# A change to a kernel

A Trainium2 kernel in raw Bass. Each change is traced through the code before it is run; then its result is given, and at the end why.

## The inputs

From the reference program:

~~~python
D_MODEL = 1024
BATCH = 1
SEQ = 512
DEPTH = 2
HEAD_DIM = 64
HEADS_A = 8
VDIM_A = 2 * HEAD_DIM
WIDTH_A = HEADS_A * VDIM_A
DILATED_GROUPS = ((128, 1), (512, 4), (2048, 16))
N_GROUPS_B = 3
HEADS_PER_GROUP_B = 4
HEADS_B = N_GROUPS_B * HEADS_PER_GROUP_B
WIDTH_B = HEADS_PER_GROUP_B * HEAD_DIM
D_FF = 4 * D_MODEL
ROPE_THETA = 500000.0
ROT_FRACTION = 4
Q_BLOCK = 128
EPS = 1e-6
NEG_INF = -1e30
Q_A_COLS = HEADS_A * 2 * HEAD_DIM
K_A_COLS = HEADS_A * 2 * HEAD_DIM
V_A_COLS = HEADS_A * VDIM_A
QKV_B_COLS = HEADS_B * HEAD_DIM
GATE_COLS = 2 * D_MODEL
IN_COLS = Q_A_COLS + K_A_COLS + V_A_COLS + 3 * QKV_B_COLS + GATE_COLS
IN_SPLITS = (
    Q_A_COLS,
    Q_A_COLS + K_A_COLS,
    Q_A_COLS + K_A_COLS + V_A_COLS,
    Q_A_COLS + K_A_COLS + V_A_COLS + QKV_B_COLS,
    Q_A_COLS + K_A_COLS + V_A_COLS + 2 * QKV_B_COLS,
    Q_A_COLS + K_A_COLS + V_A_COLS + 3 * QKV_B_COLS,
)
DEPTH_2 = 1
GRID_W = 64
CTX_LEN = 256
N_MOD = 6
MLA_HEADS = 4
MLA_NOPE = 128
def setup_inputs(seed=0):
    out = dict(first_inputs(seed))
    for name, value in second_inputs(seed + 1).items():
        if name != "x":
            out[name + "_2"] = value
    return out
def setup_inputs(seed=0):
    import zlib
    import numpy as np
    out = dict(_drawn_inputs(seed))
    spreads = {}
    factors = {'norm_mix_g': 8.0,
     'norm_mlp_g': 2.691,
     'qk_gain_a': 8.0,
     'lambda_a': 8.0,
     'subln_g_a': 8.0,
     'qk_gain_b': 8.0,
     'gate_bias': 8.0,
     'ctx_2': 6.885,
     'c_ctx_2': 3.566,
     'b_ada_2': 8.0,
     'g_norm1_2': 32.764,
     'g_cq_2': 47.748,
     'w_uq_2': 4.277,
     'g_ckv_2': 56.733,
     'g_qn_2': 42.21,
     'g_kn_2': 45.189,
     'conv_qk_2': 21.878,
     'b_igate_2': 64.0,
     'b_fgate_2': 4.682,
     'g_mlstm_2': 64.0,
     'g_norm2_2': 64.0}
    for name, (base, spread) in spreads.items():
        noise = np.random.default_rng([zlib.crc32(name.encode()), seed]).standard_normal(out[name].shape)
        drawn = base * np.exp(spread * noise) if base else spread * noise
        out[name] = __import__('jax').numpy.asarray(drawn.astype(out[name].dtype))
    for name, factor in factors.items():
        out[name] = (out[name] * factor).astype(out[name].dtype)
    return out
~~~

## The kernel

This version passes the check below. Parts that the changes do not touch are left out, as marked.

~~~python
from contextlib import ExitStack, contextmanager
import numpy as np
import concourse.bass as bass
from concourse import mybir
F32 = mybir.dt.float32
F32R = mybir.dt.float32r
I32 = mybir.dt.int32
U32 = mybir.dt.uint32
BF16 = mybir.dt.bfloat16
ACT = mybir.ActivationFunctionType
ALU = mybir.AluOpType
X = mybir.AxisListType.X
P = 128
D = 1024
KB = D // P
T = 512
TB = T // P
CTX = 256
TA = CTX + T
# ... lines 20 to 22 left out
FF = 4096
FB = FF // P
# ... lines 25 to 27 left out
BANK = 512
# ... lines 29 to 43 left out
PEER_HEADS = 8
# ... lines 45 to 66 left out
        sems = [ctx.enter_context(nc.semaphore(n)) for n in names]
# ... lines 68 to 72 left out
def bank(ps, i, n=BANK):
    return ps[:, i * BANK:i * BANK + n]
def refine(step, dve, y, sums, scale, work):
    step(dve.tensor_tensor(work, y, y, ALU.mult))
    step(dve.scalar_tensor_tensor(work, sums, EPS / scale, work, ALU.add, ALU.mult))
    step(dve.tensor_scalar(work, work, -0.5 * scale, 1.5, ALU.mult, ALU.add))
    step(dve.tensor_tensor(y, y, work, ALU.mult))
# ... lines 80 to 83 left out
A_FIRST, B_FIRST = 24, 88
A_STEPS, B_STEPS = HEADS_A * TB, 4 * TB
RAWS, SLOTS_W = 3, 5
GATE_UNIT, WB_UNIT, WA_UNIT, OUT_UNIT = 48, 64, 72, 80
GATE_TILE, WB_TILE, WA_TILE, OUT_TILE, TILES = 48, 64, 66, 74, 82
# ... lines 89 to 117 left out
    def at(name, offset, *shape, dt=F32):
        return nc.alloc_sbuf_tensor_at(name, [P, *shape], dt, offset=base + offset)
    K = 1024
    V = Named()
    V.raw = at("mix_raw", 32 * K, RAWS, D)
    V.w = at("mix_w", 44 * K, 2, SLOTS_W, D, dt=F32R)
    V.oa = at("mix_oa", 84 * K, KB, T)
    V.y = [at("mix_y_high", 84 * K, KB, T, dt=F32R), at("mix_y_low", 156 * K, KB, T, dt=F32R)]
    V.aq, V.ak, V.av, V.bq, V.bk, V.bv = ([at(f"mix_{n}{i}", (100 + 24 * i + o) * K, *shape) for i in range(2)]
                                          for n, o, shape in (("aq", 0, (4, T)), ("ak", 8, (4, T)), ("av", 16, (TB, T)),
                                                              ("bq", 0, (3, T)), ("bk", 6, (3, T)),
                                                              ("bv", 12, (TB, 3 * P))))
    V.mask = at("mix_mask", 118 * K, TB, W_B, dt=BF16)
    gates = [at("mix_gate0", 100 * K, 9, T), at("mix_gate1", 142 * K, 3, T), at("mix_gate2", 124 * K, 4, T)]
    V.gate = [gates[0][:, m] for m in range(9)] + [gates[1][:, m] for m in range(3)] + [gates[2][:, m] for m in range(4)]
    V.ob = at("mix_ob", 148 * K, 2, 2, T, dt=F32R)
    V.pa, V.wa, V.waT = at("mix_pa", 156 * K, 2, 2, T), at("mix_wa", 164 * K, 2, T), at("mix_waT", 168 * K, 2, T)
    V.sb, V.pb, V.pbT = at("mix_sb", 156 * K, 2, W_B), at("mix_pb", 162 * K, 2, W_B), at("mix_pbT", 168 * K, 2, W_B)
    V.sq = at("mix_sq", 174 * K, T)
    V.qn = at("mix_qn", 176 * K, 2, T)
    V.o = at("mix_o", 180 * K, 2, TB, P)
# ... lines 139 to 142 left out
    V.small = {}
    for name, n in names:
        V.small[name] = at(f"mix_{name}", spot, n)
        spot += (4 * n + 31) // 32 * 32
    return V
def mix_stage(nc, M, V, d, layer):
    s = V.small
    names = ([f"raw_here{n}" for n in range(RAWS)] +
# ... lines 151 to 166 stand in the diff
        def width(i):
            return 3 * P * 2 if 24 <= i < GATE_TILE else D
# ... lines 169 to 180 left out
        def _(sp):
            for i in range(TILES):
# ... lines 183 to 193 left out
                sp.dma_start(V.raw[:, i % RAWS, 0:width(i)], src).then_inc(raw_here[i % RAWS], 16)
        @block.gpsimd
        def _(pool):
            for i in LATE:
                n = width(i)
# ... lines 199 to 204 stand in the diff
            qk_back = {}
            def group(u, k):
                kind, _, _, b = unit_kind(u)
                if k == 0 and u >= 2:
                    pe.wait_ge(freed[u % 2], u // 2)
# ... lines 210 to 381 left out
            for m in range(KB):
                u = OUT_UNIT + m
                pe.wait_ge(freed[u % 2], u // 2)
                i = OUT_TILE + m
                pe.wait_ge(*lo_count(i))
                for k in range(KB):
                    if m == 0:
                        pe.wait_ge(y_ready, k + 1)
                    for n, (x, y) in enumerate(PASSES):
# ... lines 391 to 400 stand in the diff
                was = i - SLOTS_W
                if was >= 0:
                    if was >= GATE_TILE:
                        act.wait_ge(unit_done, was + 1 if was < WB_TILE else (WB_UNIT + 4 * (was - WB_TILE) + 4
                                                                              if was < WA_TILE else was + 7))
# ... lines 406 to 409 left out
                act.copy(V.w[:, HI, i % SLOTS_W, 0:n], V.raw[:, i % RAWS, 0:n]).then_inc(hi_done, 1)
            def unit_first(u):
                kind, part, which, b = unit_kind(u)
                act.wait_ge(unit_done, u + 1)
                if kind == "G":
# ... lines 415 to 418 left out
                    act.activation(V.gate[which], proj(u), ACT.Identity,
                                   bias=M.gate_bias[:, (which + 8) % 16:(which + 8) % 16 + 1]).then_inc(freed[u % 2], 1)
# ... lines 421 to 442 left out
            def unit_back(u):
# ... lines 444 to 451 left out
                act.activation(dst[:, :, b * P:(b + 1) * P],
                               M.ps[:, SIX:SIX + n * P].rearrange("p (c t) -> p c t", c=n), ACT.Identity,
                               scale=gain).then_inc(turned_back, 1)
# ... lines 455 to 508 left out
            for j in range(HALVES + 1):
# ... lines 510 to 512 left out
                if not odd:
# ... lines 514 to 516 left out
                    if j >= A_FIRST + 12 and (j - A_FIRST - 12) % 8 == 0 and (j - A_FIRST - 12) // 8 < HEADS_A:
                        h = (j - A_FIRST - 12) // 8
                        act.wait_ge(o_turned, h + 1)
                        act.activation(V.oa[:, h], bank(M.ps, 6), ACT.Identity,
                                       scale=M.subln[:, 0:1]).then_inc(turned_back, 1)
# ... lines 522 to 559 left out
            for k in range(KB):
                act.copy(M.H[:, HI, k], V.oa[:, k]).then_inc(oa_high, 1)
            high(WB_TILE + SLOTS_W)
            for m in range(KB, 2 * KB):
                act.wait_ge(freed[m % 2], (GATE_UNIT + m) // 2 + 1)
                step(act.activation(V.gate[m], V.gate[m], ACT.Sigmoid))
                act.sem_inc(opened, 1)
            high(WB_TILE + 1 + SLOTS_W)
            for m in range(KB):
                high(WA_TILE + SLOTS_W + m)
                act.wait_ge(mixed, m + 1)
# ... lines 571 to 576 stand in the diff
            def low(i):
                if i in LATE:
                    return
                n = width(i)
                dve.wait_ge(hi_done, i + 1)
# ... lines 582 to 723 left out
            for m in range(KB):
# ... lines 725 to 730 left out
                if m >= 2:
                    dve.wait_ge(y_ready, m - 1)
                elif m == 0:
                    dve.wait_ge(qk_turned, qk_count(GATE_UNIT))
                dve.tensor_tensor(V.qn[:, m % 2], V.gate[KB + m], V.gate[m], ALU.add).then_inc(mixed, 1)
                dve.wait_ge(y_high, m + 1)
                dve.tensor_tensor(V.y[LO][:, m], V.qn[:, m % 2], V.y[HI][:, m], ALU.subtract).then_inc(y_ready, 1)
            for m in range(KB):
                u = OUT_UNIT + m
                dve.wait_ge(unit_done, u + 1)
                dve.scalar_tensor_tensor(M.x[:, m], proj(u), M.mod[:, 2 * KB + m, 0:1], M.x[:, m], ALU.mult,
# ... lines 742 to 751 stand in the diff
            block, squares, summed, root, scaled, high, ready, act_done, dve_done, sq_used):
        @block.scalar
# ... lines 754 to 765 stand in the diff
                act.activation(M.H[:, HI, k], tmp[:, k % 2], ACT.Identity, bias=shift_col[:, k:k + 1],
# ... lines 767 to 782 stand in the diff
                dve.tensor_tensor(tmp[:, k % 2], M.x[:, k], rstd[:, :], ALU.mult).then_inc(scaled, 1)
                dve.wait_ge(scaled, k + 1)
                step(dve.tensor_scalar(raw[:, k % 2], tmp[:, k % 2], M.gs[:, k:k + 1], shift_col[:, k:k + 1],
# ... lines 786 to 802 stand in the diff
                sp.dma_start(E.raw_u[:, j], u_tiles[first * G + g * G + j]).then_inc(u_here[j], 16)
            def next_u(g, j):
                sp.wait_ge(u_ready, g * G + (j + 1))
                load_u(g + 1, j)
# ... lines 807 to 812 stand in the diff
                next_u(g, 2)
# ... lines 814 to 817 left out
                sp.dma_start(E.raw_v, v_tiles[first + g + 1]).then_inc(v_here, 16)
            next_u(GROUPS - 2, 2)
            next_u(GROUPS - 2, 3)
            sp.wait_ge(v_ready, (GROUPS - 1) * G)
            sp.dma_start(E.raw_v, v_tiles[first + (GROUPS - 1)]).then_inc(v_here, 16)
        def side_tile(j):
            return side.tiles[:, j]
# ... lines 825 to 839 stand in the diff
            dve.wait_ge(side.rows_here, 16 * len(side.rows))
            dve.wait_ge(side.here[j], g * (KB // slots * 16) + 16 * (m // slots + 1))
            tile = side_tile(j)
            for c, cond in enumerate(side.conds):
                to = tile
                if c + 1 < len(side.conds):
                    to = side.product[:, :]
                step(dve.tensor_tensor_reduce(to, tile, cond, 1.0, 0.0, ALU.mult, ALU.add,
                                              accum_out=side.sums[:, c, m:m + 1]))
            dve.sem_inc(side_used, 1)
# ... lines 850 to 861 left out
        def downs(pe, g):
            pe.wait_ge(v_ready, g * G + G)
            pe.wait_ge(coef_ready, g * G + 2 * G)
            for m in range(KB):
# ... lines 866 to 870 left out
                last.then_inc(v_done, 1)
        @block.tensor
        def _(pe):
            pe.sem_inc(u_done, G)
            pe.sem_inc(v_done, KB)
            ups(pe, 0)
            with pe.Fori(0, GROUPS - 1) as g:
# ... lines 878 to 883 stand in the diff
            act.sem_inc(activated, G)
# ... lines 885 to 889 left out
            def high_down(g):
                act.wait_ge(v_done, g * KB + KB)
                for j in range(G):
                    act.wait_ge(scaled, g * G + (j + 1))
# ... lines 894 to 913 left out
            with act.Fori(0, GROUPS - 2) as g:
                high_down(g)
                activations(g + 1, True)
                step.again()
# ... lines 918 to 923 stand in the diff
            dve.sem_inc(added, 4)
            dve.sem_inc(coef_ready, G)
# ... lines 926 to 929 left out
            def low_down(g):
                for j in range(G):
                    dve.wait_ge(coef_high, g * G + (j + 1))
# ... lines 933 to 969 left out
def setup_stage(nc, M, d, base):
    def at(name, offset, *shape, dt=F32):
        return nc.alloc_sbuf_tensor_at(name, [P, *shape], dt, offset=base + 1024 * offset)
    SLOTS = 8
    SUMS = 48
    ring, rows, opened = at("set_ring", 0, SLOTS, D), at("set_rows", 32, 3, D), at("set_open", 44, 3, D)
# ... lines 976 to 1047 left out
    def col(name):
        at, n = COLS[name]
        return M.cols[:, at:at + n]
# ... lines 1051 to 1088 left out
def split_places(nc, ctx, name, slots):
    def split(part, *shape):
        return ctx.enter_context(nc.sbuf_tensor(f"{name}_{part}", [P, 2, *shape], F32R))
    E = Named()
    E.slots = slots
    E.h, E.u, E.v, E.coef = split("h", KB, T), split("u", slots, D), split("v", 4, D), split("coef", 4, T)
    return E
def mlp_places(nc, base):
    def at(name, offset, *shape, dt=F32):
        return nc.alloc_sbuf_tensor_at(name, [P, *shape], dt, offset=base + 1024 * offset)
    E = Named()
    E.slots = 2
    E.u, E.v, E.coef = (at("mlp_u", 32, 2, E.slots, D, dt=F32R), at("mlp_v", 48, 2, 4, D, dt=F32R),
                        at("mlp_coef", 80, 2, 4, T, dt=F32R))
    E.raw_u, E.raw_v, E.act = at("mlp_raw_u", 96, 4, D), at("mlp_raw_v", 112, 4, D), at("mlp_act", 128, 4, T)
# ... lines 1104 to 1109 stand in the diff
    lam.lam = M.lam
    def col(name):
        at, n = COLS[name]
        return M.cols[:, at:at + n]
    def mod(i):
        return M.mod[:, i * KB:(i + 1) * KB, 0]
    M.norms = []
    V, E = mix_places(nc, base), mlp_places(nc, base)
    E.h = M.H
# ... lines 1119 to 1127 stand in the diff
        else:
            side.w, side.first, side.rows = d["w_ada2"], 0, [M.cond_rows[1], M.cond_rows[2]]
        side.slots = 4
# ... lines 1131 to 1137 stand in the diff
    N = Named()
    N.H = at("h", 0, 2, KB, TA, dt=F32R)
    N.raw, N.w = at("raw", 48, 3, D), at("w", 60, 2, 3, D, dt=F32R)
    N.cq, N.ckv, N.krg = at("cq", 84, 2, T), at("ckv", 88, TA), at("krg", 91, TA)
    N.vx = at("vx", 94, AB, ML_HEADS, P + 1)
    N.og = at("og", 106.5, TB, T)
    N.w_krg, N.raw_krg = at("w_krg", 106.5, 2, KB, 80, dt=F32R), at("raw_krg", 111.5, KB, 80)
# ... lines 1145 to 1155 stand in the diff
    N.bias, N.cells = at("bias", 179, 2, 4, AB, AB), at("cells", 180.25, 2, 64)
    N.tot = at("tot", 180.875, AB)
    N.grow, N.starts = at("grow", 181, T), at("starts", 183, TA)
    N.cols, N.g_qn, N.gcol = at("cols", 186, NCOLS2), at("g_qn", 186.34375, 2), at("gcol", 186.375, 2)
    N.gs_c = at("gs_c", 186.40625, KB)
    N.qn, N.qr, N.kn, N.kr = at("qn", 0, 4, T), at("qr", 8, 4, T), at("kn", 16, 4, TA), at("kr", 28, 4, TA)
    N.vm = at("vm", 40, AB, MLA_HEADS, P)
    N.zero = at("zero", 124.5, P)
    N.a, N.am, N.e = at("a", 52, T), at("am", 54, T), at("e", 56, 2, T)
    N.part = at("part", 60, TB, P)
    N.sqn, N.sqr, N.sqkn, N.sqkr = at("sqn", 62, T), at("sqr", 64, T), at("sqkn", 66, TA), at("sqkr", 69, TA)
    N.hq, N.hk, N.wq, N.wk = at("hq", 72, T), at("hk", 74, TA), at("wq", 77, T), at("wk", 79, TA)
    N.mix = at("mix", 62, 2, KB, T, dt=F32R)
    N.w_mla = at("w_mla", 114.5, 2560)
    N.p, N.pT = at("p", 114.5, 2, TA), at("pT", 120.5, TA)
    N.mask, N.wt = at("mask", 135, 2, T), at("wt", 139, 2, T)
    N.hs = at("hs", 149, 2, TB, P)
    N.cos, N.sin, N.rot = at("cos", 158, TA), at("sin", 161, TA), at("rot", 164, P)
    N.out_raw = at("out_raw", 165, 3, D)
    N.em, N.den = at("em", 177, 2, TB, 4), at("den", 177.25, TB)
    N.ss, N.rs, N.rwork = at("ss", 177.5, TB), at("rs", 177.75, TB), at("rwork", 178, TB)
    N.peak, N.z, N.rz = at("peak", 178.25, 2), at("z", 178.5, 2), at("rz", 178.75, 1)
    N.out_w = [(at("out_hi0", 143, D, dt=F32R), at("out_lo0", 182, D, dt=F32R)),
               (at("out_hi1", 0, D, dt=F32R), at("out_lo1", 4, D, dt=F32R)),
               (at("out_hi2", 8, D, dt=F32R), at("out_lo2", 12, D, dt=F32R))]
    return N
COLUMN_TILES = 15
def columns_stage(nc, M, N, d):
# ... lines 1184 to 1186 left out
        at, n = COLS2[name]
        return N.cols[:, at:at + n]
    def mod(i, c):
        return M.mod[:, i * KB:(i + 1) * KB, c]
# ... lines 1191 to 1194 left out
    def two(first, rows=P):
        return M.ps[0:rows, first * BANK:(first + 2) * BANK].rearrange("p (h n) -> p h n", h=2)[:, :, 0:HALF]
# ... lines 1197 to 1208 stand in the diff
        raw_here = (raw_here0, raw_here1, raw_here2)
        def lo_count(j):
            if j == 3:
                return lo_dve, 1
# ... lines 1213 to 1226 stand in the diff
            for dst, src in ((N.gsel[0], d["gsel"][0]), (N.gsel[1], d["gsel"][1]), (N.gcol, d["gcol"]),
                             (N.starts, d["starts"])):
                sp.dma_start(dst[:, :], src).then_inc(second_here, 16)
            sp.dma_start(N.sel[:, :, :], d["sel"]).then_inc(sel_here, 16)
            for j in range(3, COLUMN_TILES):
                sp.wait_ge(*lo_count(j - 3))
                sp.dma_start(N.raw[:, j % 3], d["w_in2"][j]).then_inc(raw_here[j % 3], 16)
                if j == 7:
                    sp.wait_ge(h_ready, KB)
# ... lines 1236 to 1261 left out
        def _(pe):
# ... lines 1263 to 1266 left out
            def turned(tile, k, spans, stop_inc):
                for at, n, o in spans:
                    last = split_sum(M.ps[:, o:o + n], 3, lambda x: N.w[:, x, tile % 3, k * P:(k + 1) * P],
                                     lambda y: N.H[:, y, k, at:at + n], k == 0, k == KB - 1)
                if stop_inc:
# ... lines 1272 to 1284 stand in the diff
                    if k == 0:
                        pe.wait_ge(*lo_count(j))
                    turned(j, k, [(CTX, T, j * BANK)] if j < 2 else both(2), k == KB - 1)
                if k == 0:
                    pe.wait_ge(lo_pool, 4)
# ... lines 1290 to 1379 left out
        def _(act):
            step = Steps(act, act_done)
            act.preload_act_table_set(LN_EXP)
            def high_tile(j):
                if j >= 3:
# ... lines 1385 to 1403 stand in the diff
                act.wait_ge(scaled, k + 1)
                step(act.activation(N.H[:, HI, k, 0:CTX], N.tmp[:, k % 2, 0:CTX], ACT.Identity, bias=mod(0, 1)[:, k:k + 1],
                                    scale=N.gs_c[:, k:k + 1]))
                step(act.activation(natural(N.H[:, HI, k, CTX:TA]), lat(N.tmp[:, k % 2, CTX:TA]), ACT.Identity,
                                    bias=mod(0, 0)[:, k:k + 1], scale=M.gs[:, k:k + 1]))
                act.sem_inc(high, 1)
# ... lines 1410 to 1460 left out
            for b in range(AB):
                act.wait_ge(v_done, b + 1)
# ... lines 1463 to 1465 left out
            high_tile(14)
            for b in range(TB):
                act.wait_ge(o_done, b + 1)
                act.activation(N.og[:, b], bank(M.ps, O_BANKS[b]), ACT.Sigmoid).then_inc(o_open, 1)
# ... lines 1470 to 1476 stand in the diff
            step(dve.scalar_tensor_tensor(N.gs_c[:, :], mod(1, 1), 1.0, cols("g1"), ALU.add, ALU.mult))
            step(dve.tensor_scalar(N.g_qn[:, :], cols("g_qn"), float((P + 64) ** -0.5), None, ALU.mult))
            dve.wait_ge(root, 1)
            refine(step, dve, N.rstd[:, :], sums, 1.0 / D, N.work[:, :])
            for k in range(KB):
                if k >= 2:
                    dve.wait_ge(high, k - 1)
# ... lines 1484 to 1561 left out
            total = N.cells[:, :, 24:48].rearrange("p w (h b) -> p w h b", h=4)
# ... lines 1563 to 1580 left out
def attend_stage(nc, M, N, d):
    def cols(name):
        at, n = COLS2[name]
# ... lines 1584 to 1586 left out
    def two(first, rows=P):
# ... lines 1588 to 1604 left out
    slots["o", 3] = len(slots)
    def slot_bank(*key):
# ... lines 1607 to 1623 stand in the diff
            for m in range(KB):
                if m >= RING:
                    sp.wait_ge(w_low, m - RING + 1)
                sp.dma_start(N.out_raw[:, m % RING], d["w_out2"][m]).then_inc(raw_here[m % RING], 16)
        @block.gpsimd
        def _(pool):
            pool.memset(N.zero[:, :], 0.0).then_inc(zeroed, 1)
            for m in range(KB):
# ... lines 1632 to 1637 stand in the diff
                r = slots[key]
                if r >= 2:
# ... lines 1640 to 1787 left out
            pe.wait_ge(w_low, 2)
# ... lines 1789 to 1793 left out
            for m in range(2, KB):
                pe.wait_ge(w_low, m + 1)
# ... lines 1796 to 1801 stand in the diff
            act.preload_act_table_set(LN_EXP)
            def decays(c, b):
# ... lines 1804 to 1809 left out
                for a in range(lo // P, hi // P):
                    src = N.am if b == a + 2 else N.a
                    last = act.activation(N.e[:, i % 2, a * P:(a + 1) * P], src[:, a * P:(a + 1) * P], ACT.Exp,
                                          bias=N.bias[:, way, h, a + 2, b:b + 1])
# ... lines 1814 to 1834 left out
            act.activation(N.em[:, :, :, :], N.cells[:, :, 48:64].rearrange("p w (a h) -> p w a h", h=4), ACT.Exp,
                           scale=-1.0).then_inc(em_ready, 1)
# ... lines 1837 to 1863 left out
            def weigh(n):
# ... lines 1865 to 1867 left out
                act.activation(halves(N.p[:, n % 2]), two(0), ACT.Exp, bias=N.peak[:, n % 2:n % 2 + 1],
                               accum_out=N.z[:, n % 2:n % 2 + 1]).then_inc(exped, 1)
            def high_out(m):
                act.wait_ge(raw_here[m % RING], 16 * (m // RING + 1))
# ... lines 1872 to 1877 stand in the diff
                late(n, 0)
# ... lines 1879 to 1883 left out
                act.copy(N.pT[:, :], M.ps[:, 2 * BANK:2 * BANK + TA]).then_inc(turned_back, 1)
# ... lines 1885 to 1892 left out
            high_out(2)
# ... lines 1894 to 1899 stand in the diff
            g_qn, g_kn = N.g_qn, cols("g_kn")
# ... lines 1901 to 1920 left out
            def close_combo(c):
# ... lines 1922 to 1926 left out
                sums = nd[:, :, :, P]
# ... lines 1928 to 1931 left out
                to = N.hs[:, h % 2] if way == 0 else N.part[:, :, :]
# ... lines 1933 to 2027 left out
    def at(name, offset, *shape, dt=F32):
        return nc.alloc_sbuf_tensor_at(f"peer_{name}", [P, *shape], dt, offset=base + int(offset * 1024))
# ... lines 2030 to 2034 left out
    Q.sv, Q.si, Q.at = at("sv", 78, TB, H2, TOPK), at("si", 82, TB, H2, TOPK), at("at", 86, TB, H2, TOPK, dt=U32)
# ... lines 2036 to 2040 left out
    Q.first, Q.z = at("first", 110, TB, H), at("z", 110.25, TB, H)
# ... lines 2042 to 2051 left out
    Q.rows = at("rows", 158, 4, D)
# ... lines 2053 to 2057 left out
    H2, RING = 2 * PEER_HEADS, 3
# ... lines 2059 to 2230 left out
    G, HALF_T = 8, P // 2
# ... lines 2232 to 2287 left out
def experts_stage(nc, M, Q, d, spread_dram, rows_here, out):
    G = 4
    with stage(nc, *[f"u_here{n}" for n in range(4)], *[f"v_here{n}" for n in range(4)], "w_here_even", "w_here_odd",
               "u_high", "u_ready", "v_high", "v_ready", "u_done", "v_done", "activated", "scaled", "coef_high",
               "coef_ready", "rows_used", "own_open", "own_ready", "taken", "turned", "added", "written", "act_done",
               "dve_done") as (block, *sems):
# ... lines 2294 to 2302 left out
                sp.dma_start(Q.raw_u[:, t % 4], d["u_tiles"][t]).then_inc(u_here[t % 4], 16)
# ... lines 2304 to 2306 left out
                sp.dma_start(Q.raw_v[:, t % 4], d["v_tiles"][t // 4][:, t % 4]).then_inc(v_here[t % 4], 16)
# ... lines 2308 to 2419 left out
        def _(dve):
# ... lines 2421 to 2429 left out
            def scale(t):
# ... lines 2431 to 2476 left out
            for m in range(KB):
                dve.wait_ge(turned, m + 1)
                dve.scalar_tensor_tensor(M.x[:, m], bank(M.ps, 6 + m % 2), M.mod[:, 5 * KB + m, 0:1], M.x[:, m], ALU.mult,
                                         ALU.add).then_inc(added, 1)
def block_two(nc, M, d, base, out):
    def mod(i, c=0):
        return M.mod[:, i * KB:(i + 1) * KB, c]
    M.mod = M.mods[2]
    N = two_places(nc, base)
    columns_stage(nc, M, N, d)
# ... lines 2487 to 2493 stand in the diff
    experts_stage(nc, M, Q, d, spread_dram, M.rows_here, out)
def build(nc, d, out):
    with ExitStack() as ctx:
        def sb(name, *shape, dt=F32):
            return ctx.enter_context(nc.sbuf_tensor(name, [P, *shape], dt))
        M = Named()
        M.ps = ctx.enter_context(nc.psum_tensor("ps", [P, 8 * BANK], F32))
        M.side_here = [[ctx.enter_context(nc.semaphore(f"side_here{layer}_{j}")) for j in range(5)]
                       for layer in range(2)]
        M.rows_here = [ctx.enter_context(nc.semaphore(f"rows_here{j}")) for j in range(4)]
        M.x = sb("x", KB, T)
        M.ident, M.ones, M.eps = sb("ident", P), sb("ones", P), sb("eps", 1)
        M.gs, M.g2, M.lam = sb("gs", KB), sb("g2", KB), sb("lam", 2)
        M.cols = sb("cols", NCOLS)
        M.mods = [sb("mod_first", 48, 1), sb("mod_second", 48, 1), sb("mod_third", 48, 2)]
        M.gcol, M.subln, M.nlam, M.gate_bias = sb("gcol", 4), sb("subln_s", 1), sb("nlam", 1), sb("gate_bias_s", 16)
        M.cos16, M.sin16 = sb("cos16", TB, 16), sb("sin16", TB, 16)
        M.CC, M.SS = sb("rope_cos", 4, TB, 16), sb("rope_sin", 4, TB, 16)
        d["mask"] = nc.dram_tensor("mask16", (P, TB, W_B), BF16, kind="Internal").ap()
        M.cond_rows = nc.dram_tensor("cond_rows", (3, P, D), F32, kind="Internal").ap()
        with ExitStack() as first:
            H = first.enter_context(nc.sbuf_tensor("mix_h", [P, 2, KB, T], F32R))
            M.H = H
            base = nc.sbuf_base - 32 * 1024
# ... lines 2518 to 2520 left out
def tiles(w):
# ... lines 2522 to 2578 left out
    L["w_up"] = np.concatenate([tiles(w) for w in a["w_mlp_up"]])
# ... lines 2580 to 2621 left out
    L["u_tiles"] = a["expert_u"][0].reshape(P, NKEYS, KB, P).transpose(1, 3, 2, 0).reshape(NKEYS, P, D)
    L["v_tiles"] = a["expert_v"][0].reshape(P, 32, 4, D).transpose(1, 0, 2, 3)
# ... lines 2624 to 2626 left out
    for base, p in ((0, pos // 64), (32, pos % 64)):
# ... lines 2628 to 2633 left out
    for base in (0, 32):
# ... lines 2635 to 2664 left out
~~~

## The check

Each version is built for the chip and then run in the instruction-level simulator with its race detector on. The run must end, and the outputs must be finite and agree with the reference within bounds. A version can fail by a data race, a semaphore race, a deadlock, NaN or inf, wrong values, a read of memory that it has not written, or a refusal by the build. The simulator fills memory that was never written with NaN and refuses most reads of bytes that still belong to an earlier tile.

## Change 1, to the kernel above

~~~diff
--- before.py
+++ after.py
@@ -151,16 +151,18 @@
              ["hi_done", "lo_dve", "lo_pool", "tile_used", "unit_done", "freed_even", "freed_odd", "squared", "summed",
               "rooted", "roped", "qk_turned", "turned", "o_turned", "ob_turned", "turned_back", "scored", "peaked", "exped",
               "weighed", "valued", "o_taken", "o_squared", "o_ms", "o_rooted", "o_normed", "z_ready", "b_taken", "ob_high",
-              "ob_low", "mask_here", "opened", "oa_high", "oa_low", "mixed", "y_high", "y_ready", "act_done",
-              "dve_done"])
+              "ob_low", "mask_here", "opened", "oa_high", "oa_low", "mixed", "y_high", "y_ready", "sq_made", "sq_added",
+              "act_done", "dve_done"])
     with stage(nc, *names) as (block, *sems):
         raw_here = sems[:RAWS]
         (hi_done, lo_dve, lo_pool, tile_used, unit_done, freed_even, freed_odd, squared, summed,
          rooted, roped, qk_turned, turned, o_turned, ob_turned, turned_back, scored, peaked, exped,
          weighed, valued, o_taken, o_squared, o_ms, o_rooted, o_normed, z_ready, b_taken, ob_high,
-         ob_low, mask_here, opened, oa_high, oa_low, mixed, y_high, y_ready, act_done,
-         dve_done) = sems[RAWS:]
+         ob_low, mask_here, opened, oa_high, oa_low, mixed, y_high, y_ready, sq_made, sq_added,
+         act_done, dve_done) = sems[RAWS:]
         freed = (freed_even, freed_odd)
+        squares = (V.qn[:, 0], V.qn[:, 1], V.sq[:, :])
+        total = V.o[:, 0].rearrange("p b d -> p (b d)")
         def lo_count(i):
             late = sum(1 for t in LATE if t <= i)
             return (lo_pool, late) if i in LATE else (lo_dve, i + 1 - late)
@@ -199,6 +201,7 @@
                 pool.wait_ge(hi_done, i + 1)
                 pool.tensor_tensor(V.w[:, LO, i % SLOTS_W, 0:n], V.raw[:, i % RAWS, 0:n], V.w[:, HI, i % SLOTS_W, 0:n],
                                    ALU.subtract).then_inc(lo_pool, 1)
+            add_squares(pool, squares, total, sq_made, sq_added)
         @block.tensor
         def _(pe):
             back = 0
@@ -391,10 +394,17 @@
                         last = pe.matmul(proj(u), V.w[:, x, i % SLOTS_W, k * P:(k + 1) * P], V.y[y][:, k],
                                          start=k + n == 0, stop=k == KB - 1 and n == 2)
                 last.then_inc(unit_done, 1)
+            sum_squares(pe, M, bank(M.ps, 6), squares, total, sq_made, sq_added)
         @block.scalar
         def _(act):
             step = Steps(act, act_done)
             act.preload_act_table_set(LN_EXP)
+            def square(m):
+                u = OUT_UNIT + m
+                act.wait_ge(freed[u % 2], u // 2 + 1)
+                if m >= 3:
+                    act.wait_ge(sq_added, m - 3 if m > 3 else 1)
+                act.activation(squares[m % 3], M.x[:, m], ACT.Square).then_inc(sq_made, 1)
             def high(i):
                 n = width(i)
                 act.wait_ge(raw_here[i % RAWS], 16 * (i // RAWS + 1))
@@ -571,6 +581,9 @@
                 act.copy(V.y[HI][:, m], V.qn[:, m % 2]).then_inc(y_high, 1)
             for i in range(WA_TILE + SLOTS_W + KB, TILES):
                 high(i)
+                square(i - WA_TILE - SLOTS_W - KB)
+            for m in range(TILES - WA_TILE - SLOTS_W - KB, KB):
+                square(m)
         @block.vector
         def _(dve):
             step = Steps(dve, dve_done)
@@ -742,10 +755,22 @@
                                          ALU.add).then_inc(freed[u % 2], 1)
                 if WA_TILE + SLOTS_W + KB + m < TILES:
                     low(WA_TILE + SLOTS_W + KB + m)
-def split_norm_stage(nc, M, base, g_col, scale_col, shift_col):
+def add_squares(pool, squares, total, sq_made, sq_added):
+    for m in range(1, KB - 1):
+        pool.wait_ge(sq_made, m + 1)
+        if m > 1:
+            pool.wait_ge(sq_added, m - 1)
+        pool.tensor_tensor(total, squares[0] if m == 1 else total, squares[m % 3], ALU.add).then_inc(sq_added, 1)
+def sum_squares(pe, M, out, squares, total, sq_made, sq_added):
+    pe.wait_ge(sq_added, KB - 2)
+    pe.matmul(out, M.ones[:, :], total, start=True, stop=False)
+    pe.wait_ge(sq_made, KB)
+    pe.matmul(out, M.ones[:, :], squares[(KB - 1) % 3], start=False, stop=True)
+def split_norm_stage(nc, M, base, g_col, scale_col, shift_col, summed=None):
     def at(name, offset, *shape):
         return nc.alloc_sbuf_tensor_at(f"{name}_{len(M.norms)}", [P, *shape], F32, offset=base + 1024 * offset)
     M.norms.append(None)
+    sums = bank(M.ps, summed or 0)
     sq, ln, rstd, work, tmp, raw = (at("norm_sq", 156, 2, T), at("norm_ln", 160, T), at("norm_rstd", 162, T),
                                     at("norm_work", 164, T), at("norm_tmp", 166, 2, T), at("norm_raw", 170, 2, T))
     with stage(nc, "squares", "summed", "root", "scaled", "high", "ready", "act_done", "dve_done", "sq_used") as (
@@ -754,12 +779,13 @@
         def _(act):
             step = Steps(act, act_done)
             act.preload_act_table_set(LN_EXP)
-            for k in range(KB):
-                if k >= 2:
-                    act.wait_ge(sq_used, k - 1)
-                act.activation(sq[:, k % 2], M.x[:, k], ACT.Square).then_inc(squares, 1)
-            act.wait_ge(sq_used, KB)
-            step(act.activation(ln[:, :], bank(M.ps, 0), ACT.Ln, bias=M.eps[:, 0:1], scale=1.0 / D))
+            if summed is None:
+                for k in range(KB):
+                    if k >= 2:
+                        act.wait_ge(sq_used, k - 1)
+                    act.activation(sq[:, k % 2], M.x[:, k], ACT.Square).then_inc(squares, 1)
+                act.wait_ge(sq_used, KB)
+            step(act.activation(ln[:, :], sums, ACT.Ln, bias=M.eps[:, 0:1], scale=1.0 / D))
             act.activation(rstd[:, :], ln[:, :], ACT.Exp, scale=-0.5).then_inc(root, 1)
             for k in range(KB):
                 act.wait_ge(scaled, k + 1)
@@ -767,16 +793,16 @@
                                scale=M.gs[:, k:k + 1]).then_inc(high, 1)
         @block.tensor
         def _(pe):
-            for k in range(KB):
-                pe.wait_ge(squares, k + 1)
-                pe.matmul(bank(M.ps, 0), M.ones[:, :], sq[:, k % 2], start=k == 0,
-                          stop=k == KB - 1).then_inc(sq_used, 1)
+            if summed is None:
+                for k in range(KB):
+                    pe.wait_ge(squares, k + 1)
+                    pe.matmul(sums, M.ones[:, :], sq[:, k % 2], start=k == 0, stop=k == KB - 1).then_inc(sq_used, 1)
         @block.vector
         def _(dve):
             step = Steps(dve, dve_done)
             step(dve.scalar_tensor_tensor(M.gs[:, :], scale_col, 1.0, g_col, ALU.add, ALU.mult))
             dve.wait_ge(root, 1)
-            refine(step, dve, rstd[:, :], bank(M.ps, 0), 1.0 / D, work[:, :])
+            refine(step, dve, rstd[:, :], sums, 1.0 / D, work[:, :])
             for k in range(KB):
                 if k >= 2:
                     dve.wait_ge(ready, k - 1)
@@ -786,17 +812,17 @@
                                        ALU.mult, ALU.add))
                 dve.wait_ge(high, k + 1)
                 dve.tensor_tensor(M.H[:, LO, k], raw[:, k % 2], M.H[:, HI, k], ALU.subtract).then_inc(ready, 1)
-def gated_mlp_stage(nc, M, E, u_tiles, v_tiles, first, groups, side):
+def gated_mlp_stage(nc, M, E, u_tiles, v_tiles, first, groups, side, ctx=None):
     G = 4
     GROUPS = groups
     SLOTS = E.slots
     with stage(nc, *[f"u_here{j}" for j in range(G)],
                "v_here", "u_high", "u_ready", "v_high", "v_ready", "u_done", "activated",
                "scaled", "coef_high", "coef_ready", "v_done", "added", "act_done", "dve_done",
-               "side_used") as (block, *s):
+               "side_used", "sq_made", "sq_added", "ctx_here", "ctx_made", "ctx_added") as (block, *s):
         u_here = s[:G]
         (v_here, u_high, u_ready, v_high, v_ready, u_done, activated, scaled,
-         coef_high, coef_ready, v_done, added, act_done, dve_done, side_used) = s[G:]
+         coef_high, coef_ready, v_done, added, act_done, dve_done, side_used, sq_made, sq_added, ctx_here, ctx_made, ctx_added) = s[G:]
         @block.sync
         def _(sp):
             def load_u(g, j):
@@ -807,6 +833,8 @@
             for j in range(G):
                 load_u(0, j)
             sp.dma_start(E.raw_v, v_tiles[first]).then_inc(v_here, 16)
+            if ctx is not None:
+                sp.dma_start(E.ctx[:, :, :], ctx).then_inc(ctx_here, 16)
             next_u(0, 0)
             next_u(0, 1)
             with sp.Fori(0, GROUPS - 2) as g:
@@ -825,15 +853,30 @@
         def side_source(i):
             return side.w[i]
         slots = side.slots
+        squares = [E.act[:, j] for j in range(3)]
+        total = E.act[:, 3]
         @block.gpsimd
         def _(pool):
             for c, row in enumerate(side.rows):
                 pool.dma_start(side.conds[c], row).then_inc(side.rows_here, 16)
+            if ctx is not None:
+                pool.wait_ge(ctx_here, 16)
+                for k in range(KB):
+                    if k:
+                        pool.wait_ge(ctx_added, k)
+                    to = E.ctx_sq if k else E.ctx_sum
+                    pool.tensor_tensor(to[:, :], E.ctx[:, k], E.ctx[:, k], ALU.mult).then_inc(ctx_made, 1)
+                    pool.wait_ge(ctx_made, k + 1)
+                    if k:
+                        pool.tensor_tensor(E.ctx_sum[:, :], E.ctx_sum[:, :], E.ctx_sq[:, :], ALU.add).then_inc(ctx_added, 1)
+                    else:
+                        pool.sem_inc(ctx_added, 1)
             pool.sem_inc(side_used, slots)
             with pool.Fori(0, 48 // slots) as g:
                 for j in range(slots):
                     pool.wait_ge(side_used, g * slots + (j + 1))
                     pool.dma_start(side_tile(j), side_source(side.first + g * slots + j)).then_inc(side.here[j], 16)
+            add_squares(pool, squares, total, sq_made, sq_added)
         def side_sums(dve, step, g, m):
             slots = side.slots
             j = m % slots
@@ -878,6 +921,10 @@
                 ups(pe, g + 1)
                 downs(pe, g)
             downs(pe, GROUPS - 1)
+            if ctx is not None:
+                pe.wait_ge(ctx_added, KB)
+                pe.matmul(M.ps[:, CTX:2 * CTX], M.ones[:, :], E.ctx_sum[:, :], start=True, stop=True)
+            sum_squares(pe, M, bank(M.ps, 1), squares, total, sq_made, sq_added)
         @block.scalar
         def _(act):
             step = Steps(act, act_done)
@@ -918,6 +965,13 @@
             high_down(GROUPS - 2)
             activations(GROUPS - 1, False)
             high_down(GROUPS - 1)
+            for m in range(KB):
+                act.wait_ge(added, 4 + (GROUPS - 1) * KB + m + 1)
+                if m == 0:
+                    act.wait_ge(coef_ready, GROUPS * G + G)
+                if m >= 3:
+                    act.wait_ge(sq_added, m - 3 if m > 3 else 1)
+                act.activation(squares[m % 3], M.x[:, m], ACT.Square).then_inc(sq_made, 1)
         @block.vector
         def _(dve):
             step = Steps(dve, dve_done)
@@ -1104,6 +1158,7 @@
     E.tiles, E.product, E.rows = at("mlp_tiles", 136, 4, D), at("mlp_product", 152, D), at("mlp_rows", 174, 2, D)
     E.raw_u, E.raw_v, E.act, E.tiles = E.raw_u[:, :, :], E.raw_v[:, :, :], E.act[:, :, :], E.tiles[:, :, :]
     E.sums = at("mlp_sums", 182, 2, KB)
+    E.ctx, E.ctx_sq, E.ctx_sum = at("mlp_ctx", 160, KB, CTX), at("mlp_ctx_sq", 168, CTX), at("mlp_ctx_sum", 169, CTX)
     return E
 def block_one(nc, M, d, base):
     lam = Named()
@@ -1119,9 +1174,9 @@
     for layer in range(DEPTH):
         M.mod = M.mods[layer]
         params_stage(nc, M, lam, d["cols"], None, layer)
-        split_norm_stage(nc, M, base, col("g_mix"), mod(1), mod(0))
+        split_norm_stage(nc, M, base, col("g_mix"), mod(1), mod(0), 1 if layer else None)
         mix_stage(nc, M, V, d, layer)
-        split_norm_stage(nc, M, base, col("g_mlp"), mod(4), mod(3))
+        split_norm_stage(nc, M, base, col("g_mlp"), mod(4), mod(3), 6)
         side = Named()
         if layer == 0:
             side.w, side.first, side.rows = d["w_ada"], 48, [M.cond_rows[0]]
@@ -1131,7 +1186,8 @@
         side.conds = [E.rows[:, c] for c in range(len(side.rows))]
         side.tiles, side.product, side.sums, side.out = E.tiles, E.product, E.sums, M.mods[layer + 1]
         side.here, side.rows_here = M.side_here[layer][0:4], M.side_here[layer][4]
-        gated_mlp_stage(nc, M, E, d["w_up"], d["w_down"], layer * (FB // 4), FB // 4, side)
+        gated_mlp_stage(nc, M, E, d["w_up"], d["w_down"], layer * (FB // 4), FB // 4, side,
+                        d["ctx"] if layer else None)
 def two_places(nc, base):
     def at(name, offset, *shape, dt=F32):
         return nc.alloc_sbuf_tensor_at(f"two_{name}", [P, *shape], dt, offset=base + int(offset * 1024))
@@ -1145,11 +1201,11 @@
     N.mq_raw, N.mk_raw = at("mq_raw", 114.5, 2, T + 2), at("mk_raw", 118.75, 2, TA + 4)
     N.gsel = [at("gsel_i", 118.5625, 36), at("gsel_f", 124.8125, 36)]
     N.mq, N.mk = at("mq", 125, 2, T), at("mk", 129, 2, TA)
-    N.ctx, N.rows = at("ctx", 135, KB, CTX), at("rows", 135, 4, TA)
+    N.ctx, N.rows = at("ctx", 160, KB, CTX), at("rows", 135, 4, TA)
     N.nat_a, N.nat_d, N.nat_m = at("nat_a", 147, T), at("nat_d", 149, TA), at("nat_m", 152, T)
     N.sel = at("sel", 154, 8, P)
-    N.sq, N.rstd, N.work = at("sq", 158, 2, TA), at("rstd", 164, TA), at("work", 167, TA)
-    N.tmp, N.plain = at("tmp", 170, 2, TA), at("plain", 176, 2, TA)
+    N.rstd, N.work = at("rstd", 168, TA), at("work", 171, TA)
+    N.tmp, N.plain = at("tmp", 174, 2, TA), at("plain", 135, 2, TA)
     N.sqc, N.sqk = at("sqc", 158, 2, T), at("sqk", 162, TA)
     N.rq, N.rk, N.lwork = at("rq", 165, T), at("rk", 167, TA), at("lwork", 170, TA)
     N.conv, N.sig = at("conv", 173, 2, T), at("sig", 177, T)
@@ -1197,12 +1253,12 @@
     def halves(x):
         return x.rearrange("p (h n) -> p h n", h=2)
     with stage(nc, "raw_here0", "raw_here1", "raw_here2", "krg_here", "first_here", "second_here", "sel_here",
-               "grow_here", "late_here", "squares", "sq_used", "root", "scaled", "high", "h_ready", "hi_done", "lo_pool",
+               "grow_here", "late_here", "root", "scaled", "high", "h_ready", "hi_done", "lo_pool",
                "lo_dve", "tile_used", "unit_done", "copied", "gated", "rows_in", "biased", "logs", "squared", "summed",
                "rooted", "refined", "latent_done", "nat_ready", "spread", "bordered", "convolved", "opened", "conv_done",
                "v_done", "v_copied", "o_done", "o_open", "act_done", "dve_done") as (
             block, raw_here0, raw_here1, raw_here2, krg_here, first_here, second_here, sel_here,
-            grow_here, late_here, squares, sq_used, root, scaled, high, h_ready, hi_done, lo_pool,
+            grow_here, late_here, root, scaled, high, h_ready, hi_done, lo_pool,
             lo_dve, tile_used, unit_done, copied, gated, rows_in, biased, logs, squared, summed,
             rooted, refined, latent_done, nat_ready, spread, bordered, convolved, opened, conv_done,
             v_done, v_copied, o_done, o_open, act_done, dve_done):
@@ -1213,14 +1269,13 @@
             return lo_pool, j + 1
         def hi_count(j):
             return j + 1 if j < 3 else j + 2
-        sums = M.ps[:, 6 * BANK + CTX:8 * BANK]
+        sums = M.ps[:, CTX:2 * BANK]
         jobs = [(N.mq_raw[:, n], n, T, 0, N.mq[:, n], 0, 0.125) for n in range(2)]
         jobs += [(N.mk_raw[:, n], 2 + n, CTX, 0, N.mk[:, n], 0, 1.0) for n in range(2)]
         jobs += [(N.mk_raw[:, n], 2 + n, T, CTX + 2, N.mk[:, n], CTX, 1.0) for n in range(2)]
         @block.sync
         def _(sp):
             sp.dma_start(N.cols[:, :], d["cols2"]).then_inc(first_here, 16)
-            sp.dma_start(N.ctx[:, :, :], d["ctx"]).then_inc(first_here, 16)
             for j in range(3):
                 sp.dma_start(N.raw[:, j], d["w_in2"][j]).then_inc(raw_here[j], 16)
             sp.dma_start(N.raw_krg[:, :, :], d["w_krg"]).then_inc(krg_here, 16)
@@ -1272,13 +1327,6 @@
                     last.then_inc(unit_done, 1)
             def both(first):
                 return [(0, HALF, first * BANK), (HALF, HALF, (first + 1) * BANK)]
-            pe.wait_ge(squares, 1)
-            for k in range(KB):
-                pe.wait_ge(squares, k + 1)
-                pe.matmul(M.ps[:, 6 * BANK + CTX:7 * BANK], M.ones[:, :], N.sq[:, k % 2, 0:CTX],
-                          start=k == 0, stop=k == KB - 1)
-                pe.matmul(bank(M.ps, 7), M.ones[:, :], N.sq[:, k % 2, CTX:TA], start=k == 0,
-                          stop=k == KB - 1).then_inc(sq_used, 1)
             for k in range(KB):
                 pe.wait_ge(h_ready, k + 1)
                 for j in range(3):
@@ -1385,19 +1433,11 @@
                     act.wait_ge(*used(j - 3))
                 act.wait_ge(raw_here[j % 3], 16 * (j // 3 + 1))
                 act.copy(N.w[:, HI, j % 3], N.raw[:, j % 3]).then_inc(hi_done, 1)
-            act.wait_ge(first_here, 32)
-            for k in range(KB):
-                if k >= 2:
-                    act.wait_ge(sq_used, k - 1)
-                step(act.activation(N.sq[:, k % 2, 0:CTX], N.ctx[:, k], ACT.Square))
-                step(act.activation(N.sq[:, k % 2, CTX:TA], M.x[:, k], ACT.Square))
-                act.sem_inc(squares, 1)
-            for j in range(3):
-                high_tile(j)
-            act.wait_ge(sq_used, KB)
             step(act.activation(N.rstd[:, :], sums, ACT.Ln, bias=M.eps[:, 0:1], scale=1.0 / D))
             step(act.activation(N.rstd[:, :], N.rstd[:, :], ACT.Exp, scale=-0.5))
             act.sem_inc(root, 1)
+            for j in range(3):
+                high_tile(j)
             act.wait_ge(krg_here, 16)
             act.copy(N.w_krg[:, HI], N.raw_krg[:, :, :]).then_inc(hi_done, 1)
             for k in range(KB):
@@ -1470,7 +1510,7 @@
         @block.vector
         def _(dve):
             step = Steps(dve, dve_done)
-            dve.wait_ge(first_here, 32)
+            dve.wait_ge(first_here, 16)
             for c in range(2):
                 step(dve.tensor_tensor(M.mod[:, :, c], M.mod[:, :, c], cols("ada_b"), ALU.add))
             step(dve.scalar_tensor_tensor(M.gs[:, :], mod(1, 0), 1.0, cols("g1"), ALU.add, ALU.mult))
@@ -1607,17 +1647,18 @@
         return (4 + slots[key] % 2) * BANK
     nd = M.ps[:, 6 * BANK:8 * BANK].rearrange("p (g n) -> p g n", g=2)[:, :, 0:2 * P + 2].rearrange(
         "p g (a d) -> p g a d", a=2)
-    U_N, RING = 3, 3
+    RING = 3
+    squares, total = (N.e[:, 0], N.e[:, 1], N.am[:, :]), N.a[:, :]
     with stage(nc, "raw_here0", "raw_here1", "raw_here2", "v_done", "v_copied", "q_done", "k_done", "q_sq", "k_sq",
                "q_sum", "k_sum", "q_root", "k_root", "q_normed", "k_normed", "q_rot", "k_rot", "q_roped", "k_roped",
                "filled", "taken", "masked", "decayed", "weighed", "summed", "em_ready", "h_taken", "ss_ready", "s_root",
                "hn_ready", "o_high", "scored", "peaked", "exped", "scaled", "turned", "turned_back", "valued", "m_high",
-               "m_low", "w_high", "w_low", "tile_done", "added", "zeroed", "act_done", "dve_done") as (
+               "m_low", "w_high", "w_low", "tile_done", "added", "zeroed", "sq_made", "sq_added", "act_done", "dve_done") as (
             block, raw_here0, raw_here1, raw_here2, v_done, v_copied, q_done, k_done, q_sq, k_sq,
             q_sum, k_sum, q_root, k_root, q_normed, k_normed, q_rot, k_rot, q_roped, k_roped,
             filled, taken, masked, decayed, weighed, summed, em_ready, h_taken, ss_ready, s_root,
             hn_ready, o_high, scored, peaked, exped, scaled, turned, turned_back, valued, m_high,
-            m_low, w_high, w_low, tile_done, added, zeroed, act_done, dve_done):
+            m_low, w_high, w_low, tile_done, added, zeroed, sq_made, sq_added, act_done, dve_done):
         raw_here = (raw_here0, raw_here1, raw_here2)
         @block.sync
         def _(sp):
@@ -1632,6 +1673,7 @@
                 pool.wait_ge(w_high, m + 1)
                 hi, lo = N.out_w[m % RING]
                 pool.tensor_tensor(lo[:, :], N.out_raw[:, m % RING], hi[:, :], ALU.subtract).then_inc(w_low, 1)
+            add_squares(pool, squares, total, sq_made, sq_added)
         @block.tensor
         def _(pe):
             def fill(key):
@@ -1796,6 +1838,7 @@
                 if m >= 4:
                     pe.wait_ge(added, m - 3)
                 project(m, range(KB))
+            sum_squares(pe, M, bank(M.ps, 6), squares, total, sq_made, sq_added)
         @block.scalar
         def _(act):
             step = Steps(act, act_done)
@@ -1872,6 +1915,11 @@
                 if m >= RING:
                     act.wait_ge(tile_done, m - RING + 1)
                 act.copy(N.out_w[m % RING][0][:, :], N.out_raw[:, m % RING]).then_inc(w_high, 1)
+            def square(m):
+                act.wait_ge(added, m + 1)
+                if m >= 3:
+                    act.wait_ge(sq_added, m - 3 if m > 3 else 1)
+                act.activation(squares[m % 3], M.x[:, m], ACT.Square).then_inc(sq_made, 1)
             weigh(0)
             for n in range(HEAD_STEPS):
                 h, b = divmod(n, TB)
@@ -1894,6 +1942,9 @@
             out_high(3)
             for m in range(3, KB):
                 high_out(m)
+                square(m - 3)
+            for m in range(KB - 3, KB):
+                square(m)
         @block.vector
         def _(dve):
             step = Steps(dve, dve_done)
@@ -2487,7 +2538,7 @@
     attend_stage(nc, M, N, d)
     Q = peer_places(nc, base)
     M.H = Q.h
-    split_norm_stage(nc, M, base, M.g2[:, :], mod(4), mod(3))
+    split_norm_stage(nc, M, base, M.g2[:, :], mod(4), mod(3), 6)
     spread_dram = nc.dram_tensor("expert_weights", (NKEYS, P, DENSE), F32, kind="Internal").ap()
     route_stage(nc, M, Q, d)
     spread_stage(nc, M, Q, spread_dram)
~~~

### Trace

1. Hunks in diff order.
 - mix names: adds `sq_made`, `sq_added`; `squares` = `V.qn[:, 0]`, `V.qn[:, 1]`, `V.sq`; `total` = `V.o[:, 0]`.
 - mix GpSimd, TensorE, ScalarE: `add_squares`, `sum_squares` into bank 6, `square(m)` between and after the last `high(i)`.
 - helpers `add_squares`, `sum_squares`; `split_norm_stage` takes `summed` and skips its own squares.
 - `gated_mlp_stage`: `ctx` load, GpSimd context squares, matmuls into bank 0 (columns 256 to 511) and bank 1, ScalarE squares into `E.act`.
 - `mlp_places`: `E.ctx` 160K, `ctx_sq` 168K, `ctx_sum` 169K.
 - `block_one`: `summed` is 1 or None, then 6; `ctx` in layer 1.
 - `two_places`: `N.ctx` to 160, `rstd` 168, `work` 171, `tmp` 174, `plain` 135; `N.sq` goes.
 - `columns_stage`: square loop and its semaphores go, `sums` becomes columns 256 to 1023, `first_here` wait 32 becomes 16.
 - `attend_stage`: `squares` in `N.e` and `N.am`, `total` in `N.a`, the helpers, `square(m)` inside the `high_out` loop.
 - `block_two`: norm reads bank 6.

2. Helper counts. `for m in range(1, KB - 1)` gives m = 1 to 6, six increments of `sq_added`. m=1 adds `squares[0]` and `squares[1]` after `sq_made` 2; m=2 waits `sq_added` 1 and adds `squares[2]`; m=6 adds `squares[0]` after `sq_made` 7. The eighth square sits in `squares[1]` and reaches PSUM by the second matmul after `sq_made` 8.
 Overwrites: square 3 takes slot 0, read by add 1, and waits 1; square 4 takes slot 1, add 1, and waits 1; square 5 waits 2 for add 2; square 6 waits 3; square 7 waits 4. Every wait covers the reader, and each semaphore has one incrementing engine.

3. mix: can `square` stall the weight pipeline? `range(WA_TILE + SLOTS_W + KB, TILES)` is 79, 80, 81, so squares 0, 1, 2 are interleaved; none reaches `if m >= 3`. Square 0 waits `freed[0]` 41, raised by VectorE for unit 80, which needs tile 74. High 80 waits `unit_done` 82, unit 81 on tile 75. Squares 3 to 7 come after the last `high`, and GpSimd's LATE loop needs only `hi_done`. No cycle here.

4. mix memory: `V.qn` was last read by VectorE before `y_ready` reached 8, which TensorE awaited in unit 80. `V.sq` and `V.o` belong to the attention part that feeds those units. The chain `unit_done`, `freed`, `sq_made` orders the new writes after them. All GpSimd operands are in SBUF, as the Trainium skill's PSUM page requires.

5. MLP: `act.wait_ge(coef_ready, GROUPS * G + G)` with the initial `dve.sem_inc(coef_ready, G)` is 36 for eight groups, every low part done, so `E.act` is free. `added` starts at 4; `4 + 56 + m + 1` names the last group's add m. GpSimd reaches `add_squares` only after 48 side tiles, whose `side_used` increments come from VectorE and do not wait on squares. The cycle suspected there does not exist. The ups and downs bank lines are left out; `coef_ready` precedes the final downs.

6. Context sums: k=0 writes `ctx_sum`, waits `ctx_made` 1, raises `ctx_added` to 1. k=1 waits 1, squares into `ctx_sq`, waits `ctx_made` 2, adds, `ctx_added` 2. k=7 ends at 8, which TensorE awaits. `E.ctx` spans 160K to 168K, then 1K and 1K up to 170K, below `mlp_rows` at 174K; the norm's buffers there belong to a finished stage.

7. columns: does `N.ctx` hold data? `E.ctx` and `N.ctx` are both offset 160 from `base`; the call that passes `base` to `block_two` is left out. `N.rstd` 168 to 171, `work` to 174, `tmp` to 180 are disjoint from it. `sqc`, `sqk`, `rq` overlap it, but they come from projected units that need `h_ready` 8. Banks 0 and 1 hold `sums`; `turned(j, k, ...)` overwrites them only after `h_ready` 1, which follows `refine`. The context sums occupy the first 256 columns, matching `rstd[0:CTX]`.

8. attend, ScalarE order. The tail is:
 `for m in range(3, KB): high_out(m); square(m - 3)`.
 By hand: m=3 does `high_out(3)` and `square(0)`, waiting `added` 1. m=4: `high_out(4)`, `square(1)`. m=5: `high_out(5)`, `square(2)`. m=6: `high_out(6)`, then `square(3)`, which waits `added` 4 and `sq_added` 1. m=7 would do `high_out(7)`. Here, unlike in mix, squares 3 and 4 are inside the loop.

9. Who raises `sq_added` to 1? Only `add_squares` on GpSimd, called after that engine's loop `for m in range(KB):` with `pool.wait_ge(w_high, m + 1)`. Its position is outside the loop by its indentation. At m=7 GpSimd waits `w_high` 8. `w_high` rises only in `high_out`, one per call; after `high_out(6)` it is 7.
 Could `high_out(7)` have been issued earlier? `out_high`, defined in lines not printed, is a different helper; the printed calls are `high_out(2)` and the loop 3 to 7, with 0 and 1 earlier. The count of eight in tile order, and the slot `N.out_w[7 % 3]` still holding tile 4 until `tile_done` 5, leave `high_out(7)` in the loop's last trip.

10. Closing the ring: ScalarE at `square(3)` waits for `sq_added` 1. GpSimd stands at `w_high` 8, ahead of `add_squares`. `w_high` 8 lies behind `square(3)` in ScalarE's in-order stream. TensorE can still finish tiles 0 to 6 and VectorE can add them, but neither touches `sq_added` or `w_high`; TensorE then stops at `w_low` 8. The wait cannot be met on any schedule.

11. Weighing. Earlier stages show covered counts and lifetimes; their unseen bank choices leave small doubt. The attend ring is certain on every schedule. The forecast is a hang: ScalarE in `square(3)` and GpSimd before `add_squares` waiting on each other.

Verdict before the run: it deadlocks (chance of passing: 3 in 100).

### Result

The version read memory that it had not written, or went out of bounds.

~~~text
RuntimeError: Attempt to read data for psum tensor ps (id: 1) accessed memory that's partially uninitialized
~~~

## Why change 1 failed

Another version passed the same check. Against the failing version (the hunks that bear on the fault; 3 others are left out):

~~~diff
--- before.py
+++ after.py
@@ -755,8 +755,8 @@
                                          ALU.add).then_inc(freed[u % 2], 1)
                 if WA_TILE + SLOTS_W + KB + m < TILES:
                     low(WA_TILE + SLOTS_W + KB + m)
-def add_squares(pool, squares, total, sq_made, sq_added):
-    for m in range(1, KB - 1):
+def add_squares(pool, squares, total, sq_made, sq_added, tiles=range(1, KB - 1)):
+    for m in tiles:
         pool.wait_ge(sq_made, m + 1)
         if m > 1:
             pool.wait_ge(sq_added, m - 1)
@@ -766,11 +766,11 @@
     pe.matmul(out, M.ones[:, :], total, start=True, stop=False)
     pe.wait_ge(sq_made, KB)
     pe.matmul(out, M.ones[:, :], squares[(KB - 1) % 3], start=False, stop=True)
-def split_norm_stage(nc, M, base, g_col, scale_col, shift_col, summed=None):
+def split_norm_stage(nc, M, base, g_col, scale_col, shift_col, sums_bank=None):
     def at(name, offset, *shape):
         return nc.alloc_sbuf_tensor_at(f"{name}_{len(M.norms)}", [P, *shape], F32, offset=base + 1024 * offset)
     M.norms.append(None)
-    sums = bank(M.ps, summed or 0)
+    sums = bank(M.ps, sums_bank or 0)
     sq, ln, rstd, work, tmp, raw = (at("norm_sq", 156, 2, T), at("norm_ln", 160, T), at("norm_rstd", 162, T),
                                     at("norm_work", 164, T), at("norm_tmp", 166, 2, T), at("norm_raw", 170, 2, T))
     with stage(nc, "squares", "summed", "root", "scaled", "high", "ready", "act_done", "dve_done", "sq_used") as (
@@ -779,7 +779,7 @@
         def _(act):
             step = Steps(act, act_done)
             act.preload_act_table_set(LN_EXP)
-            if summed is None:
+            if sums_bank is None:
                 for k in range(KB):
                     if k >= 2:
                         act.wait_ge(sq_used, k - 1)
@@ -793,7 +793,7 @@
                                scale=M.gs[:, k:k + 1]).then_inc(high, 1)
         @block.tensor
         def _(pe):
-            if summed is None:
+            if sums_bank is None:
                 for k in range(KB):
                     pe.wait_ge(squares, k + 1)
                     pe.matmul(sums, M.ones[:, :], sq[:, k % 2], start=k == 0, stop=k == KB - 1).then_inc(sq_used, 1)
@@ -1673,7 +1674,9 @@
                 pool.wait_ge(w_high, m + 1)
                 hi, lo = N.out_w[m % RING]
                 pool.tensor_tensor(lo[:, :], N.out_raw[:, m % RING], hi[:, :], ALU.subtract).then_inc(w_low, 1)
-            add_squares(pool, squares, total, sq_made, sq_added)
+                if m >= 5:
+                    add_squares(pool, squares, total, sq_made, sq_added, [m - 4])
+            add_squares(pool, squares, total, sq_made, sq_added, range(4, KB - 1))
         @block.tensor
         def _(pe):
             def fill(key):
~~~

The new parameter of `split_norm_stage(..., summed=None)` is overwritten by the stage's own unpacking, `block, squares, summed, root, scaled, ...`. `sums = bank(M.ps, summed or 0)` runs before that, so the bank is right. `if summed is None:` runs inside `_(act)` and `_(pe)`, after the name holds a semaphore, so it is false in every call.

The layer 0 call passes `1 if layer else None`, thus None. Bank 0 is chosen, but ScalarE makes no squares and TensorE issues no matmul into `sums`. ScalarE still runs `act.activation(ln[:, :], sums, ACT.Ln, ...)`: likely the refused read, since the message names only `ps`. The calls that pass 1 or 6 should skip, so they are unaffected. Before the change the squares ran unconditionally.

The deciding rules are Python's scoping, in the code, and the check's ban on unwritten PSUM reads, in the message.

Renaming the parameter `sums_bank`, in the signature, `sums` and both tests, restores the eight matmuls: a cure. A chip would be harmed: the norm would use whatever bank 0 held, and the Trainium skill's PSUM page says nothing resets data within a process (not run).

The trace in hindsight. Step 1 noted that the norm "takes `summed` and skips its own squares", and no later step entered that function. Step 11's "Earlier stages show covered counts" assumed the None path still worked. The kernel listing's line `block, squares, summed, root, ...`, a few lines above the place of `if summed is None:`, showed the rebinding, and the layer 0 call showed who needed that path.

Steps 8 to 10 found a second fault that the code supports: `square(3)` waits for `sq_added` 1 while GpSimd waits for `w_high` 8. It lies in a later stage, so this run never reached it (not run), and the verdict's deadlock is not what stopped this run. The passing version lacks it: `add_squares(..., [m - 4])` from `m >= 5` lets add 1 follow `w_high` 6.

Step 7 is not tested by this run. The change drops the load into `N.ctx` and relies on the bytes that `E.ctx` loaded at the same offset; this run never reached that read.

To carry over. When a change adds a parameter used as a switch, check that no later unpacking in the function, such as a stage's semaphore tuple, rebinds the name before the switch is tested; then trace the call that takes the default.
